# A change to a kernel

A Trainium2 kernel in raw Bass. Each change is traced through the code before it is run; then its result is given, and at the end why.

## The inputs

From the reference program:

~~~python
D_MODEL = 1024
BATCH = 1
SEQ = 256
DEPTH = 2
GRID_W = 64
CTX_LEN = 256
HEAD_DIM = 64
ROPE_THETA = 10000.0
NORM_EPS = 1e-6
NEG_INF = -1e30
A_HEADS = 8
A_KV_HEADS = 2
A_WINDOW = 128
A_BLOCK = 128
B_HEADS = 8
NA_ROWS = 8
NA_COLS = 16
NA_COL_BLOCK = 16
NA_BAND = 32
C_HEADS = 4
C_VDIM = 2 * HEAD_DIM
C_BLOCK = 128
PEER_HEADS = 8
PEER_KEYS = 128
PEER_TOPK = 16
PEER_QDIM = 256
N_EXPERTS = PEER_KEYS * PEER_KEYS
PEER_CHUNK = 128
A_Q_W = A_HEADS * HEAD_DIM
A_KV_W = A_KV_HEADS * HEAD_DIM
B_W = B_HEADS * HEAD_DIM
C_QK_W = C_HEADS * 2 * HEAD_DIM
C_V_W = C_HEADS * C_VDIM
IN_SPLITS = (A_Q_W, A_KV_W, A_KV_W, B_W, B_W, B_W, C_QK_W, C_QK_W, C_V_W, D_MODEL, D_MODEL, D_MODEL)
IN_W = 6912
kernel_name = "hybrid_dit_gqa_natten_diffattn_peer"
_drawn_inputs = setup_inputs
def setup_inputs(seed: int = 0) -> dict:
    key = jax.random.key(seed)
    ks = jax.random.split(key, 24)
    D = D_MODEL
    def nrm(k, shape, s):
        return jax.random.normal(k, shape, jnp.float32) * s
    return {
        "x": nrm(ks[0], (BATCH, SEQ, D), 1.0),
        "c": nrm(ks[1], (BATCH, D), 1.0),
        "ctx": nrm(ks[2], (BATCH, CTX_LEN, D), 1.0),
        "c_ctx": nrm(ks[3], (D,), 1.0),
        "w_mod": nrm(ks[4], (DEPTH, D, 6 * D), 0.5 * D ** -0.5),
        "b_mod": nrm(ks[5], (DEPTH, 6 * D), 0.01),
        "g_norm1": 1.0 + nrm(ks[6], (DEPTH, D), 0.05),
        "g_norm2": 1.0 + nrm(ks[7], (DEPTH, D), 0.05),
        "w_in": nrm(ks[8], (DEPTH, D, IN_W), D ** -0.5),
        "a_sink": nrm(ks[9], (DEPTH, A_HEADS), 0.5),
        "b_rpb": nrm(ks[10], (DEPTH, B_HEADS, 2 * NA_ROWS - 1, 2 * NA_COLS - 1), 0.1),
        "c_lambda": nrm(ks[11], (DEPTH, 4, HEAD_DIM), 0.1),
        "c_subln": 1.0 + nrm(ks[12], (DEPTH, C_V_W), 0.05),
        "w_branch_a": nrm(ks[13], (DEPTH, A_Q_W, D), A_Q_W ** -0.5),
        "w_branch_b": nrm(ks[14], (DEPTH, B_W, D), B_W ** -0.5),
        "w_branch_c": nrm(ks[15], (DEPTH, C_V_W, D), C_V_W ** -0.5),
        "w_out": nrm(ks[16], (DEPTH, D, D), D ** -0.5),
        "peer_wq": nrm(ks[17], (DEPTH, D, PEER_HEADS * PEER_QDIM), D ** -0.5),
        "peer_keys": nrm(ks[18], (DEPTH, PEER_HEADS, 2, PEER_KEYS, PEER_QDIM // 2), (PEER_QDIM // 2) ** -0.5),
        "peer_u": nrm(ks[19], (DEPTH, N_EXPERTS, D), D ** -0.5),
        "peer_v": nrm(ks[20], (DEPTH, N_EXPERTS, D), PEER_HEADS ** -0.5),
        "g_final": 1.0 + nrm(ks[21], (D,), 0.05),
    }
def setup_inputs(seed=0):
    import zlib
    import numpy as np
    out = dict(_drawn_inputs(seed))
    spreads = {}
    factors = {'b_mod': 3.599,
     'g_norm1': 3.926,
     'g_norm2': 2.738,
     'a_sink': 8.0,
     'b_rpb': 8.0,
     'c_lambda': 3.005,
     'c_subln': 4.996}
    for name, (base, spread) in spreads.items():
        noise = np.random.default_rng([zlib.crc32(name.encode()), seed]).standard_normal(out[name].shape)
        drawn = base * np.exp(spread * noise) if base else spread * noise
        out[name] = __import__('jax').numpy.asarray(drawn.astype(out[name].dtype))
    for name, factor in factors.items():
        out[name] = (out[name] * factor).astype(out[name].dtype)
    return out
~~~

## The kernel

This version passes the check below. Parts that the changes do not touch are left out, as marked.

~~~python
import math
from contextlib import ExitStack
import numpy as np
import concourse.bass as bass
from concourse import mybir
P = 128
D = 1024
DC = D // P
N_LAT = 256
N_CTX = 256
T = N_LAT + N_CTX
TT = T // P
DEPTH = 2
GRID_W = 64
HD = 64
KEYS = 128
# ... lines 17 to 22 left out
LAM_INIT = [0.8 - 0.6 * math.exp(-0.3 * l) for l in range(DEPTH)]
# ... lines 24 to 28 left out
QKV_PAIRS = 15
MERGE_PAIRS = 18
WOUT_PAIRS = 4
# ... lines 32 to 37 stand in the diff
NU = len(UNITS)
ROPED = [k for k, (name, _) in enumerate(UNITS) if name[0] != "b"]
UNIT_AT = {unit: k for k, unit in enumerate(UNITS)}
STREAMS = [[0, 1], [0]]
PASSES = [(0, 1), (0, 0), (1, 0)]
STEPS = [[(l, s, u, qt) for s in STREAMS[l] for u in range(12) for qt in range(2)] for l in range(DEPTH)]
STEP0 = [0, len(STEPS[0])]
BIASED = {}
for _l in range(DEPTH):
# ... lines 47 to 51 left out
def _number():
    at, dram = 0, 0
    def run(count, experts=None, again=None):
        nonlocal at, dram
        RUNS.append((at, count, experts, dram if again is None else again))
# ... lines 57 to 60 left out
    for half in range(2):
        MOD_AT[0].append(run(MOD_PAIRS // 2))
    for l in range(DEPTH):
        QKV_AT.append(run(QKV_PAIRS))
        MERGE_AT.append(run(MERGE_PAIRS))
        WOUT_AT.append(run(WOUT_PAIRS))
        first = dram
        for n, stream in enumerate([1, 0] if l == 0 else [0]):
            again = first if n else None
            WQ_AT.append(run(WQ_PAIRS, again=again))
            keys = [run(1, again=None if again is None else again + WQ_PAIRS)]
            if l == 0 and n == 0:
                MOD_AT[1].append(run(MOD_PAIRS // 2))
                keys.append(run(1, again=first + WQ_PAIRS))
                MOD_AT[1].append(run(MOD_PAIRS // 2))
            KEYS_AT.append(keys)
            UV_AT.append(run(KEYS, experts=l))
    return at, dram
TOTAL_PAIRS, DRAM_PAIRS = _number()
def is_experts(p):
    return any(at <= p < at + KEYS for at in UV_AT)
def through(p):
    return sum(is_experts(q) == is_experts(p) for q in range(p + 1))
C_G1, C_G2, C_BMOD, C_SUBLN = 0, DC, 2 * DC, 2 * DC + MOD_UNITS
C_LAYER = C_SUBLN + 4
# ... lines 86 to 95 stand in the diff
    ALU = mybir.AluOpType
    ACT = mybir.ActivationFunctionType
    AX = mybir.AxisListType
    ctx = ExitStack()
    with ctx:
        def sb(name, shape, dt=fp32):
            return ctx.enter_context(nc.sbuf_tensor(name, shape, dt))
        def sem(name):
            return ctx.enter_context(nc.semaphore(name))
        x = sb("x", [P, DC, T])
        h2 = sb("h2", [P, DC, N_LAT])
        ring = sb("ring", [P, RING, PAIR])
        small = sb("small", [P, C_ALL])
        const = sb("const", [P, K_ALL])
        cond = sb("cond", [P, DC, 2])
        modc = sb("modc", [P, MOD_UNITS, 2])
# ... lines 112 to 118 stand in the diff
        iota = const[:, K_IOTA:K_IOTA + P]
        rot = const[:, K_ROT:K_ROT + P]
# ... lines 121 to 125 left out
        mod_raw = sb("mod_raw", [P, MOD_UNITS, 2])
        with nc.sbuf_tensor("att", [P, 31744], fp32) as big:
# ... lines 128 to 141 left out
        rstd = big[:, o + 1024:o + 1536]
# ... lines 143 to 145 left out
        o += 4096
        bias = big[:, o:o + 1024].rearrange("p (b m k) -> p b m k", b=2, m=2)
# ... lines 148 to 155 stand in the diff
        v_lo = sb("v_lo", [P, 2, D], fp32r)
        h_hi = sb("h_hi", [P, DC, N_LAT], fp32r)
        h_lo = sb("h_lo", [P, DC, N_LAT], fp32r)
        w_hi = sb("w_hi", [P, 2, N_LAT], fp32r)
        w_lo = sb("w_lo", [P, 2, N_LAT], fp32r)
        gates = big[:, 0:ROWS * N_LAT].rearrange("p (i t) -> p i t", i=ROWS)
# ... lines 162 to 171 left out
        posf = big[:, o + 4352:o + 4608]
        hot = big[:, o + 4608:o + 6656].rearrange("p (h k i) -> p h k i", h=PH, k=TOPK)
# ... lines 174 to 182 stand in the diff
        inputs_in = sem("inputs_in")
        bias_arrived = [sem(f"bias_arrived{i}") for i in range(2)]
# ... lines 185 to 187 left out
        mod_cols_done = sem("mod_cols_done")
        mod_cols_copied = sem("mod_cols_copied")
# ... lines 190 to 196 stand in the diff
        sq_summed = sem("sq_summed")
        scaled = sem("scaled")
# ... lines 199 to 221 left out
        x_ready = sem("x_ready")
# ... lines 223 to 231 left out
        hot_j_ready = sem("hot_j_ready")
        hot_i_equal = sem("hot_i_equal")
        hot_i_ready = sem("hot_i_ready")
        hot_used = sem("hot_used")
# ... lines 236 to 244 left out
        gates_copied = sem("gates_copied")
        s_done = sem("s_done")
        gelu_done = sem("gelu_done")
        w_ready = sem("w_ready")
# ... lines 249 to 262 left out
        def norm_x(n):
            return [(0, 0, T), (8, N_LAT, T), (16, 0, N_LAT), (24, 0, T), (32, 0, N_LAT), (40, 0, N_LAT)][n]
        block = ctx.enter_context(nc.Block())
# ... lines 266 to 271 stand in the diff
                    sp.wait_ge(v_lo_ready if is_experts(held) else released, i * RING + through(held))
                sp.dma_start(ring[:, p % RING, :], src).then_inc(arrived[p % RING], 16)
            for p, count, experts, first in RUNS:
                def src(k):
                    return stream_in[first + k, :, :] if experts is None else experts_in[experts, k, :, :]
# ... lines 277 to 279 left out
                if rounds > 1:
                    with sp.Fori(0, rounds - 1) as i:
# ... lines 282 to 285 left out
            sp.wait_ge(out_ready, 1)
            sp.dma_start(out, h2[:, :, :]).then_inc(out_stored, 16)
            sp.wait_ge(out_stored, 16)
        @block.tensor
        def _(pe):
            mm = nc.tensor.matmul
            def mod(l, half, banks):
                p0 = MOD_AT[l][half]
                done = (2 * l + half) * (MOD_GROUPS // 2)
# ... lines 295 to 310 left out
                for u in range(MOD_UNITS // 2):
                    last = nc.tensor.transpose(ps[:, banks[0], 2 * u:2 * u + 2], mod_rows[:, u * P:(u + 1) * P],
                                               ident[0:2, 0:2])
                last.then_inc(mod_cols_done, 1)
            def sums(n):
                _, c0, c1 = norm_x(n)
# ... lines 317 to 382 left out
            def attention(l):
                steps = STEPS[l]
                def keys_of(s):
                    return (0, T) if s == 0 else (N_LAT, T)
                def scores(n):
                    _, s, u, qt = steps[n]
# ... lines 389 to 399 left out
                def transposes(n):
                    _, s, u, qt = steps[n]
                    a = STEP0[l] + n
                    k0, k1 = keys_of(s)
                    pe.wait_ge(prob_ready, a + 1)
                    if a >= 1:
                        pe.wait_ge(probt_copied, a)
                    for m in range(2 if u < 8 else 1):
                        for t in range((k1 - k0) // P):
                            last = nc.tensor.transpose(ps[:, 4 + m, t * P:(t + 1) * P],
                                                       prob[:, a % 2, m, t * P:(t + 1) * P], ident)
                    last.then_inc(probt_done, 1)
                def values(n):
                    _, s, u, qt = steps[n]
                    a = STEP0[l] + n
                    k0, k1 = keys_of(s)
                    nt = (k1 - k0) // P
                    pe.wait_ge(probt_copied, a + 1)
                    if a >= 2:
                        pe.wait_ge(y_copied, a - 1)
                    y = ps[:, 6 + a % 2, 0:P]
                    for m in range(2 if u < 8 else 1):
                        for t in range(nt):
                            tile = k0 // P + t
                            if u < 4:
                                v, rows = va[:, tile, 64 * m:64 * m + 64], slice(64 * m, 64 * m + 64)
                            elif u < 8:
                                c0 = 128 * (u - 4) + 64 * m
                                v, rows = vb[:, tile, c0:c0 + 64], slice(64 * m, 64 * m + 64)
                            else:
                                v, rows = vc[:, tile, 128 * (u - 8):128 * (u - 7)], slice(0, 128)
                            last = mm(y[rows, :], v, probt[:, a % 2, m, t * P:(t + 1) * P],
                                      start=(t == 0), stop=(t == nt - 1))
                    last.then_inc(y_done, 1)
                pe.wait_ge(roped, (l + 1) * len(ROPED))
                pe.wait_ge(v_copied, 9 * (l + 1))
# ... lines 436 to 445 stand in the diff
                    g = 4 * l + h
                    pe.wait_ge(cn_sq, g + 1)
# ... lines 448 to 496 left out
            def peer(r):
                p0 = WQ_AT[r]
                pe.wait_ge(h_ready, (1, 2, 4)[r] * DC + DC)
                for u in range(16):
# ... lines 501 to 504 left out
                    for c in range(DC):
                        last = mm(ps[:, u % 4, 0:N_LAT], block_of(p0, u * DC + c), h2[:, c, :],
# ... lines 507 to 528 left out
                    last.then_inc(pickt_done, 1)
                pe.wait_ge(pickt_copied, 2 * (r + 1))
                pe.wait_ge(h_lo_ready, r + 1)
# ... lines 532 to 554 stand in the diff
                            pe.wait_ge(w_full_ready, i * 4 + (n0 + k - 3))
                        for c in range(DC):
                            cols = slice(c * P, (c + 1) * P)
# ... lines 558 to 562 left out
                    def expert_values(i, k):
                        pe.wait_ge(v_lo_ready, i * 4 + (n0 + k + 1))
                        pe.wait_ge(w_ready, i * 4 + (n0 + k + 1))
                        for tt in range(2):
                            toks = slice(tt * P, (tt + 1) * P)
                            for w, v in ((w_hi, v_hi), (w_hi, v_lo), (w_lo, v_hi)):
                                for d in range(2):
                                    last = mm(ps[:, 4 + 2 * tt + d, :], w[:, k % 2, toks],
# ... lines 571 to 576 left out
                    with pe.Fori(1, ROWS // 4) as i:
# ... lines 578 to 583 left out
                    expert_values(ROWS // 4 - 1, 3)
# ... lines 585 to 587 left out
                for c in range(DC):
                    if c == 0:
                        pe.wait_ge(acc_copied, 4 * (r + 1))
                    for tt in range(2):
                        o = (c % 2) * 256 + tt * P
# ... lines 593 to 599 stand in the diff
                sums((0, 3)[l])
                if l == 0:
# ... lines 602 to 615 left out
        def _(act):
            act.dma_start(const[:, :], const_in_dram).then_inc(inputs_in, 16)
            act.dma_start(x[:, :, :], x_in).then_inc(inputs_in, 16)
            order = [0]
            def link(ins):
                order[0] += 1
                ins.then_inc(act_order, 1)
                act.wait_ge(act_order, order[0])
            def root(at, w):
                act.wait_ge(inverse_ready, at + 1)
                nc.scalar.activation(rstd[:, 0:w], rstd[:, 0:w], ACT.Sqrt).then_inc(root_ready, 1)
            def squares(n):
                need, c0, c1 = norm_x(n)
                if need:
                    act.wait_ge(x_ready, need)
# ... lines 631 to 637 left out
            def mod_half(l, half, banks):
                done = (2 * l + half) * (MOD_GROUPS // 2)
                for g in range(MOD_GROUPS // 2):
                    act.wait_ge(mod_group_done, done + g + 1)
                    if g == 0 and done:
                        act.wait_ge(mod_cols_done, 2 * l + half)
                    nc.scalar.activation(mod_rows[:, g * 512:(g + 1) * 512], ps[0:2, banks[g % 2], :], ACT.Copy)\
                        .then_inc(mod_row_copied, 1)
                act.wait_ge(mod_cols_done, 2 * l + half + 1)
                first = half * MOD_UNITS // 2
                if l and half == 0:
# ... lines 649 to 652 left out
            def shifts(n, l, kind, streams, dst):
                for c in range(DC):
                    act.wait_ge(scaled, n * DC + c + 1)
                    for at, s in enumerate(streams):
# ... lines 657 to 670 stand in the diff
                    mod_half(0, 1, (6, 7))
                    root(root_at(0), T)
                shifts((0, 3)[l], l, 0, [0, 1], h1)
                for k, (name, u) in enumerate(UNITS):
                    w = N_LAT if (l == DEPTH - 1 and name[1] == "q") else T
                    act.wait_ge(proj_done, l * NU + k + 1)
                    nc.scalar.activation(feat[:, k, 0:w], ps[:, k % 4, 0:w], ACT.Copy,
                                         scale=HD ** -0.5 if name[1] == "q" else 1.0).then_inc(proj_copied, 1)
                steps = STEPS[l]
                def exps(i):
                    _, s, u, qt = steps[i]
# ... lines 682 to 686 left out
                    st = stat[:, a % 2, :]
                    if u < 4:
                        nc.scalar.activation(st[:, 6:8], st[:, 10:12], ACT.Exp)
                    for m in range(2):
                        last = nc.scalar.activation(prob[:, a % 2, m, 0:nk], ps[:, 2 * (a % 2) + m, 0:nk], ACT.Exp,
                                                    bias=st[:, 2 + m:3 + m], accum_out=st[:, 4 + m:5 + m])
                    last.then_inc(exp_ready, 1)
                def copy_probt(i):
                    _, s, u, qt = steps[i]
# ... lines 696 to 704 left out
                for i in range(len(steps)):
                    if i + 1 < len(steps):
                        exps(i + 1)
                    copy_probt(i)
                act.wait_ge(y_copied, STEP0[l] + len(steps))
# ... lines 710 to 723 left out
                for r, (pl, s) in enumerate(PASSES):
# ... lines 725 to 727 left out
                    shifts((1, 2, 4)[r], l, 3, [s], h2)
# ... lines 729 to 732 left out
                    nc.scalar.activation(h_hi[:, :, :], h2[:, :, :], ACT.Copy).then_inc(h_hi_ready, 1)
                    def split_u(i, m):
                        wait_pair(act, UV_AT[r] + m, i)
                        if not isinstance(i, int) or i * 4 + r * KEYS + m >= 2:
                            act.wait_ge(s_done, i * 4 + (r * KEYS + m - 1))
                        nc.scalar.activation(u_hi[:, m % 2, :], ring[:, (UV_AT[r] + m) % RING, 0:D], ACT.Copy)\
                            .then_inc(u_hi_ready, 1)
                    def split_v(i, m):
                        if not isinstance(i, int) or i * 4 + r * KEYS + m >= 2:
                            act.wait_ge(values_done, i * 4 + (r * KEYS + m - 1))
                        nc.scalar.activation(v_hi[:, m % 2, :], ring[:, (UV_AT[r] + m) % RING, D:2 * D], ACT.Copy)\
                            .then_inc(v_hi_ready, 1)
                    def pick_exps(tt):
                        act.wait_ge(topd_ready, 2 * r + tt + 1)
                        nc.scalar.activation(ex, tv, ACT.Exp).then_inc(topexp_ready, 1)
# ... lines 748 to 757 left out
                    for tt in range(2):
                        act.wait_ge(pickt_done, 2 * r + tt + 1)
                        nc.scalar.activation(pickt[:, :, tt * P:(tt + 1) * P],
# ... lines 761 to 779 stand in the diff
                            nc.scalar.activation(ps[:, k, 0:N_LAT], ps[:, k, 0:N_LAT], ACT.Gelu)\
                                .then_inc(gelu_done, 1)
                            m = half * ROWS + k
# ... lines 783 to 786 left out
                        with act.Fori(0, ROWS // 4 - 1) as i:
                            for k in range(4):
                                tile(i, k)
                        for k in range(4):
                            tile(ROWS // 4 - 1, k, 4 - k if half == HALVES - 1 else KEYS)
# ... lines 792 to 797 left out
        def _(pool):
            for l in range(DEPTH):
                for a, b in BIASED.items():
# ... lines 801 to 808 left out
                    pool.dma_start(bias[:, b % 2, :, :], bias_in[l, u // 2, u % 2, :, :, :])\
                        .then_inc(bias_arrived[b % 2], 16)
                for r, (pl, s) in enumerate(PASSES):
# ... lines 812 to 826 stand in the diff
            v = nc.vector
            order = [0]
            def link(ins):
                order[0] += 1
                ins.then_inc(dve_order, 1)
                dve.wait_ge(dve_order, order[0])
            def inverse_root(at, src, dst, count):
                link(v.tensor_scalar(dst, src, 1.0 / count, EPS, ALU.mult, ALU.add))
                v.reciprocal(dst, dst).then_inc(inverse_ready, 1)
                dve.wait_ge(root_ready, at + 1)
            def norm(n, gain, streams, dst):
                need, c0, c1 = norm_x(n)
                dve.wait_ge(sq_summed, (n + 1) * DC)
                inverse_root(root_at(n), ps[:, 0, 0:c1 - c0], rstd[:, 0:c1 - c0], D)
                for c in range(DC):
                    for at, s in enumerate(streams):
                        cols = slice(at * N_LAT, (at + 1) * N_LAT)
# ... lines 844 to 861 stand in the diff
                for kind, gcol, dst in ((1, C_G1, a1), (4, C_G2, a2)):
                    last = v.scalar_tensor_tensor(dst[:, :, :], modc[:, kind * DC:(kind + 1) * DC, :], 1.0,
                                                  small[:, base + gcol:base + gcol + DC].unsqueeze(2)
                                                  .to_broadcast([P, DC, 2]), ALU.add, ALU.mult)
                last.then_inc(mod_ready, 1)
                dve.wait_ge(mod_ready, l + 1)
            def rope(l):
                for r, k in enumerate(ROPED):
# ... lines 870 to 873 left out
                    v.tensor_tensor(t, ps[:, 4 + g % 2, 0:N_LAT], sin, ALU.mult)
                    link(v.tensor_tensor(f, f, cos, ALU.mult))
                    v.tensor_tensor(f, f, t, ALU.add).then_inc(roped, 1)
# ... lines 877 to 882 left out
            def attention(l):
                steps = STEPS[l]
                sinks = small[:, C_SINK + 8 * l:C_SINK + 8 * (l + 1)]
                def maxima(i):
                    _, s, u, qt = steps[i]
                    a = STEP0[l] + i
                    nk = T if s == 0 else N_CTX
                    st = stat[:, a % 2, :]
                    b = 2 * (a % 2)
                    dve.wait_ge(scores_done, a + 1)
                    if s == 0 and u < 8:
                        if u < 4:
                            add = mask[:, qt, :].unsqueeze(1).to_broadcast([P, 2, N_LAT])
                        else:
                            tile = BIASED[a]
                            dve.wait_ge(bias_arrived[tile % 2], 16 * (tile // 2 + 1))
                            add = bias[:, tile % 2, :, :]
                        link(v.tensor_tensor(ps[:, b:b + 2, 0:N_LAT], ps[:, b:b + 2, 0:N_LAT], add, ALU.add))
                    link(v.tensor_reduce(st[:, 0:2], ps[:, b:b + 2, 0:nk], AX.X, ALU.max))
                    if u < 4:
                        link(v.tensor_tensor(st[:, 0:2], st[:, 0:2], sinks[:, 2 * u:2 * u + 2], ALU.max))
                        v.tensor_tensor(st[:, 10:12], sinks[:, 2 * u:2 * u + 2], st[:, 0:2], ALU.subtract)
                    v.tensor_scalar(st[:, 2:4], st[:, 0:2], -1.0, None, ALU.mult).then_inc(max_ready, 1)
                def normalise(i):
                    _, s, u, qt = steps[i]
                    a = STEP0[l] + i
                    nk = T if s == 0 else N_CTX
                    st = stat[:, a % 2, :]
                    dve.wait_ge(exp_ready, a + 1)
                    if u < 4:
                        link(v.tensor_tensor(st[:, 4:6], st[:, 4:6], st[:, 6:8], ALU.add))
                    link(v.reciprocal(st[:, 8:10], st[:, 4:6]))
                    p0, p1 = prob[:, a % 2, 0, 0:nk], prob[:, a % 2, 1, 0:nk]
                    if u < 8:
# ... lines 917 to 923 stand in the diff
                    a = STEP0[l] + i
                    dve.wait_ge(y_done, a + 1)
                    t0 = s * N_LAT + qt * P
                    v.tensor_copy(yt[:, u, t0:t0 + P], ps[:, 6 + a % 2, 0:P]).then_inc(y_copied, 1)
                maxima(0)
                for i in range(len(steps)):
# ... lines 930 to 937 stand in the diff
                for h in range(4):
                    dve.wait_ge(cn_sum, 4 * l + h + 1)
                    inverse_root(root_at(l=l, h=h), ps[:, h, 0:n], rstd[:, 0:n], P)
                    link(v.scalar_tensor_tensor(yt[:, 8 + h, 0:n], yt[:, 8 + h, 0:n],
                                                small[:, l * C_LAYER + C_SUBLN + h:l * C_LAYER + C_SUBLN + h + 1],
                                                rstd[:, 0:n], ALU.mult, ALU.mult))
                    v.tensor_scalar(yt[:, 8 + h, 0:n], yt[:, 8 + h, 0:n], 1.0 - LAM_INIT[l], None, ALU.mult)\
                        .then_inc(cn_ready, 1)
            def merge(l):
                n = T if len(STREAMS[l]) == 2 else N_LAT
                for j in range(DC):
                    for b in range(3):
# ... lines 950 to 954 left out
                        v.tensor_tensor(dst, ps[:, (2 * g + 1) % 8, 0:n], sig[:, g % 2, 0:n], ALU.mult)\
                            .then_inc(prod_done, 1)
                        if b:
                            dve.wait_ge(prod_done, m + 1)
                            add = v.tensor_tensor(mt[:, j, 0:n], mt[:, j, 0:n], dst, ALU.add)
                            if b == 1:
                                link(add)
                            else:
                                add.then_inc(m_ready, 1)
                for j in range(DC):
                    dve.wait_ge(wout_done, DC * l + j + 1)
                    for at, s in enumerate(STREAMS[l]):
                        cols = slice(at * N_LAT, (at + 1) * N_LAT)
                        last = v.scalar_tensor_tensor(x[:, j, cols], ps[:, j, cols], modc[:, 2 * DC + j, s:s + 1],
                                                      x[:, j, cols], ALU.mult, ALU.add)
                    last.then_inc(x_ready, 1)
            def top16(srcs, values, indices):
                for q in range(0, len(srcs), 4):
                    four = range(q, q + 4)
                    size = 1024 // 4
                    for u in four:
                        last = v.max(values[u][:, 0:8], srcs[u])
                    link(last)
                    for u in four:
                        w = work[:, (u - q) * size:(u - q) * size + srcs[u].shape[-1]]
                        last = v.match_replace(w, values[u][:, 0:8], srcs[u], USED)
                    link(last)
                    for u in four:
                        w = work[:, (u - q) * size:(u - q) * size + srcs[u].shape[-1]]
                        last = v.max(values[u][:, 8:16], w)
                    link(last)
                    for u in four:
                        w = work[:, (u - q) * size:(u - q) * size + srcs[u].shape[-1]]
                        v.max_index(indices[u][:, 0:8], values[u][:, 0:8], srcs[u])
                        last = v.max_index(indices[u][:, 8:16], values[u][:, 8:16], w)
                link(last)
            def picks_of(r, tt):
# ... lines 992 to 999 left out
                link(v.tensor_tensor(cand.rearrange("p h (i j) -> p h i j", i=TOPK), first, second, ALU.add))
# ... lines 1001 to 1005 left out
                link(v.tensor_scalar(pos2[:, HK:2 * HK], pos, 15, None, ALU.bitwise_and))
                v.tensor_tensor(tv, tv, exs[:, 8:16].unsqueeze(2).to_broadcast([P, PH, TOPK]), ALU.subtract)\
                    .then_inc(topd_ready, 1)
                link(v.tensor_copy(posf, pos2))
                steps16 = iota[:, 0:TOPK].unsqueeze(1).unsqueeze(1).to_broadcast([P, PH, TOPK, TOPK])
                halves = sif.rearrange("p (h w) k -> p h w k", w=2)
                for w in range(2):
                    at = posf[:, w * HK:(w + 1) * HK].rearrange("p (h k) -> p h k", h=PH)
                    link(v.tensor_tensor(hot, steps16, at.unsqueeze(3).to_broadcast([P, PH, TOPK, TOPK]),
                                         ALU.is_equal))
                    link(v.tensor_tensor(hot, hot, halves[:, :, w, :].unsqueeze(2)
                                         .to_broadcast([P, PH, TOPK, TOPK]), ALU.mult))
                    link(v.tensor_reduce(picks[:, tt, w, :].rearrange("p (h k) -> p h k", h=PH), hot, AX.X, ALU.add))
                dve.wait_ge(topexp_ready, 2 * r + tt + 1)
                link(v.tensor_reduce(exs[:, 0:8], ex, AX.X, ALU.add))
                link(v.reciprocal(exs[:, 8:16], exs[:, 0:8]))
                v.tensor_tensor(picks[:, tt, 2, :].rearrange("p (h k) -> p h k", h=PH), ex,
                                exs[:, 8:16].unsqueeze(2).to_broadcast([P, PH, TOPK]), ALU.mult)\
                    .then_inc(picks_ready, 1)
            def peer(r, l, s):
                dve.wait_ge(h_hi_ready, r + 1)
                v.tensor_tensor(h_lo[:, :, :], h2[:, :, :], h_hi[:, :, :], ALU.subtract).then_inc(h_lo_ready, 1)
                def split_u(i, m):
                    dve.wait_ge(u_hi_ready, i * 4 + (r * KEYS + m + 1))
                    v.tensor_tensor(u_lo[:, m % 2, :], ring[:, (UV_AT[r] + m) % RING, 0:D], u_hi[:, m % 2, :],
                                    ALU.subtract).then_inc(u_lo_ready, 1)
                def split_v(i, m):
                    dve.wait_ge(v_hi_ready, i * 4 + (r * KEYS + m + 1))
                    v.tensor_tensor(v_lo[:, m % 2, :], ring[:, (UV_AT[r] + m) % RING, D:2 * D], v_hi[:, m % 2, :],
                                    ALU.subtract).then_inc(v_lo_ready, 1)
                for tt in range(2):
                    picks_of(r, tt)
                split_u(0, 0)
                split_u(0, 1)
# ... lines 1040 to 1051 stand in the diff
                                        ALU.is_equal).then_inc(hot_i_equal, 1)
# ... lines 1053 to 1064 stand in the diff
                        v.tensor_tensor(wfull[:, k % 2, :], ps[:, k, 0:N_LAT], gates[:, i * 4 + k, :], ALU.mult)\
                            .then_inc(w_full_ready, 1)
                        if not isinstance(i, int) or i * 4 + n >= 2:
                            dve.wait_ge(values_done, i * 4 + (n - 1))
                        dve.wait_ge(w_full_ready, i * 4 + (n + 1))
                        v.tensor_copy(w_hi[:, k % 2, :], wfull[:, k % 2, :]).then_inc(w_hi_ready, 1)
                        dve.wait_ge(w_hi_ready, i * 4 + (n + 1))
                        v.tensor_tensor(w_lo[:, k % 2, :], wfull[:, k % 2, :], w_hi[:, k % 2, :], ALU.subtract)\
                            .then_inc(w_ready, 1)
                        m = half * ROWS + k
# ... lines 1075 to 1080 left out
                    with dve.Fori(1, ROWS // 4 - 1) as i:
                        for k in range(4):
                            tile(i, k)
                    for k in range(4):
                        tile(ROWS // 4 - 1, k, 4 - k if half == HALVES - 1 else KEYS)
                for c in range(DC):
                    dve.wait_ge(outt_done, DC // 2 * r + c // 2 + 1)
                    o = (c % 2) * 256
# ... lines 1089 to 1095 stand in the diff
                rope(l)
                attention(l)
                head_norm(l)
                merge(l)
                for r, (pl, s) in enumerate(PASSES):
                    if pl == l:
                        norm((1, 2, 4)[r], a2, [s], h2)
                        peer(r, l, s)
            dve.wait_ge(sq_summed, 6 * DC)
            inverse_root(root_at(5), ps[:, 0, 0:N_LAT], rstd[:, 0:N_LAT], D)
            for c in range(DC):
                last = v.scalar_tensor_tensor(h2[:, c, :], x[:, c, 0:N_LAT], small[:, C_GF + c:C_GF + c + 1],
                                              rstd[:, 0:N_LAT], ALU.mult, ALU.mult)
            last.then_inc(out_ready, 1)
IN_SPLITS = (512, 128, 128, 512, 512, 512, 512, 512, 512, 1024, 1024, 1024)
def blocks(w):
    return w.reshape(-1, P, P).transpose(1, 0, 2)
def head_order():
    return np.concatenate([np.arange(h * HD, (h + 1) * HD) for u in range(4) for h in (u, u + 4)])
def wide(w):
    n = w.shape[1] // 512
    return w.reshape(DC, P, n, 4, P).transpose(1, 2, 0, 3, 4).reshape(P, n * DC * 4, P)
def pairs(parts):
    whole = np.concatenate(parts, axis=1)
    return whole.reshape(P, -1, BLOCKS * P).transpose(1, 0, 2)
def weight_stream(w_in, wa, wb, wc, w_out, wq, keys):
    at = np.concatenate([[0], np.cumsum(IN_SPLITS)])
# ... lines 1123 to 1125 left out
    which = {"aq": 0, "ak": 1, "bq": 3, "bk": 4, "cq": 6, "ck": 7}
    out = [blocks(part[which[name]][:, u * P:(u + 1) * P]) for name, u in UNITS]
    out.append(blocks(part[2]))
    for i in (5, 8):
        out.append(wide(part[i]))
    for j in range(DC):
        cols = slice(j * P, (j + 1) * P)
        for gate, branch in ((9, wa), (10, wb), (11, wc)):
            out += [blocks(part[gate][:, cols]), blocks(branch[:, cols])]
    out += [blocks(w_out[:, j * P:(j + 1) * P]) for j in range(DC)]
    out += [blocks(wq[:, u * P:(u + 1) * P]) for u in range(16)]
    out.append(keys.reshape(16, KEYS, P).transpose(2, 0, 1))
    return pairs(out)
def expert_pairs(u, v):
    ut = u.reshape(DEPTH, KEYS, KEYS, DC, P).transpose(0, 1, 4, 3, 2).reshape(DEPTH, KEYS, P, D)
    return np.concatenate([ut, v.reshape(DEPTH, KEYS, KEYS, D)], axis=3)
def bias_tiles(rpb):
    t = np.arange(N_LAT)
    row, col = t // GRID_W, t % GRID_W
    start = np.clip(col - 8, 0, GRID_W - 16)
    inside = (col[None, :] >= start[:, None]) & (col[None, :] < start[:, None] + 16)
    dr = row[None, :] - row[:, None] + 7
    dc = np.clip(col[None, :] - col[:, None], -15, 15) + 15
    n = rpb.shape[2] * rpb.shape[3]
    padded = np.concatenate([rpb.reshape(DEPTH, 8, n), np.full((DEPTH, 8, 1), NEG, rpb.dtype)], axis=2)
    full = padded[:, :, np.where(inside, dr * rpb.shape[3] + dc, n)]
    return np.ascontiguousarray(full.reshape(DEPTH, 4, 2, 2, P, N_LAT).transpose(0, 1, 3, 4, 2, 5))
def columns(v):
    return v.reshape(-1, P).T
def constants():
    out = np.zeros((P, K_ALL), np.float32)
    out[:, K_IDENT:K_IDENT + P] = np.eye(P)
    out[:, K_ONES:K_ONES + P] = 1.0
    out[:, K_IOTA:K_IOTA + P] = np.arange(P)
    for f in range(P):
        if f % HD < HD // 2:
            out[f + HD // 2, K_ROT + f] = -1.0
        else:
            out[f - HD // 2, K_ROT + f] = 1.0
    t = np.arange(N_LAT)
    n_freq = HD // 4
    inv = np.float32(10000.0) ** (-np.arange(n_freq, dtype=np.float32) / np.float32(n_freq))
    ang = np.concatenate([(t // GRID_W).astype(np.float32)[:, None] * inv,
                          (t % GRID_W).astype(np.float32)[:, None] * inv], axis=1)
    f = np.arange(P) % (HD // 2)
    out[:, K_COS:K_COS + N_LAT] = np.cos(ang).T[f]
    out[:, K_SIN:K_SIN + N_LAT] = np.sin(ang).T[f]
    far = np.abs(t[:, None] - t[None, :]) > 128
    out[:, K_MASK:K_MASK + 512] = np.where(far, NEG, 0.0).reshape(2, P, N_LAT).transpose(1, 0, 2).reshape(P, 512)
    return out
def kernel(**inputs):
    import concourse.bacc as bacc
    from concourse.bass_utils import run_bass_kernel_spmd
    a = {k: np.asarray(v) for k, v in inputs.items()}
    def feature_major(m):
        return m.T.reshape(DC, P, -1).transpose(1, 0, 2)
    x = np.ascontiguousarray(np.concatenate([feature_major(a["x"][0]), feature_major(a["ctx"][0])], axis=2))
    small = []
    for l in range(DEPTH):
# ... lines 1185 to 1191 stand in the diff
    stream = np.concatenate([mods[0], layers[0], mods[1], layers[1]], axis=0)
    assert stream.shape[0] == DRAM_PAIRS
# ... lines 1194 to 1199 stand in the diff
        "experts_in": expert_pairs(a["peer_u"], a["peer_v"]),
    }
# ... lines 1202 to 1205 left out
    build(nc, *args, out)
    res = run_bass_kernel_spmd(nc, [arrays], core_ids=[0])
    got = res.results[0]["out"]
    return np.ascontiguousarray(got.transpose(2, 1, 0).reshape(1, N_LAT, D))
~~~

## The check

Each version is built for the chip and then run in the instruction-level simulator with its race detector on. The run must end, and the outputs must be finite and agree with the reference within bounds. A version can fail by a data race, a semaphore race, a deadlock, NaN or inf, wrong values, a read of memory that it has not written, or a refusal by the build. The simulator fills memory that was never written with NaN and refuses most reads of bytes that still belong to an earlier tile.

## Change 1, to the kernel above

~~~diff
--- before.py
+++ after.py
@@ -32,6 +32,8 @@
 WQ_PAIRS = 8
 HALVES = 2
 ROWS = KEYS // HALVES
+HOT = 4
+GROUPS = N_LAT // 8
 MOD_GROUPS = 6 * D // 512
 UNITS = ([("aq", u) for u in range(4)] + [("ak", 0)] + [("bq", u) for u in range(4)] + [("bk", u) for u in range(4)]
          + [("cq", u) for u in range(4)] + [("ck", u) for u in range(4)])
@@ -86,10 +88,9 @@
 C_GF = DEPTH * C_LAYER
 C_COND = C_GF + DC
 C_SINK = C_COND + 2 * DC
-C_LAM = C_SINK + DEPTH * 8
-C_ALL = C_LAM + DEPTH * 4 * HD
+C_ALL = C_SINK + DEPTH * 8
 K_IDENT, K_ONES, K_IOTA, K_ROT, K_ZERO, K_COS, K_SIN, K_MASK, K_ALL = 0, 128, 256, 384, 512, 640, 896, 1152, 1664
-def build(nc, x_in, small_in, const_in_dram, bias_in, stream_in, experts_in, out):
+def build(nc, x_in, small_in, lambda_in, const_in_dram, bias_in, stream_in, experts_in, out):
     fp32 = mybir.dt.float32
     fp32r = mybir.dt.float32r
     u32 = mybir.dt.uint32
@@ -112,7 +113,7 @@
         a1 = sb("a1", [P, DC, 2])
         a2 = sb("a2", [P, DC, 2])
         stat = sb("stat", [P, 2, 12])
-        lam = sb("lam", [P, 8])
+        lam = sb("lam", [P, 12])
         ps = ctx.enter_context(nc.psum_tensor("ps", [P, 8, 512], fp32))
         ident = const[:, K_IDENT:K_IDENT + P]
         ones = const[:, K_ONES:K_ONES + P]
@@ -148,8 +149,7 @@
         mt = big[:, 0:DC * T].rearrange("p (c t) -> p c t", c=DC)
         big = sb("gate_region", [P, ROWS * N_LAT])
         pickt = sb("pickt", [P, 3, N_LAT])
-        hots = sb("hots", [P, 3072])
-        wfull = sb("wfull", [P, 2, N_LAT])
+        hots = sb("hots", [P, HOT * 8 * (ROWS + KEYS)])
         u_hi = sb("u_hi", [P, 2, D], fp32r)
         u_lo = sb("u_lo", [P, 2, D], fp32r)
         v_hi = sb("v_hi", [P, 2, D], fp32r)
@@ -174,9 +174,10 @@
         ex = big[:, o + 6656:o + 6784].rearrange("p (h k) -> p h k", h=PH)
         exs = big[:, o + 6784:o + 6800]
         picks = big[:, o + 6912:o + 7680].rearrange("p (b w k) -> p b w k", b=2, w=3)
-        hot_i = hots[:, 0:1024].rearrange("p (b q i) -> p b q i", b=2, q=8)
-        hot_j = hots[:, 1024:3072].rearrange("p (b q j) -> p b q j", b=2, q=8)
-        mod_rows = hots[0:2, :]
+        hot_i = hots[:, 0:HOT * 8 * ROWS].rearrange("p (b q i) -> p b q i", b=HOT, q=8)
+        hot_j = hots[:, HOT * 8 * ROWS:].rearrange("p (b q j) -> p b q j", b=HOT, q=8)
+        wfull = hots[:, 0:2 * N_LAT].rearrange("p (b t) -> p b t", b=2)
+        mod_rows = hots[0:2, 0:6 * D // 2]
         accs = hots[:, 0:2048].rearrange("p (b d) -> p b d", b=2)
         arrived = [sem(f"arrived{i}") for i in range(RING)]
         released = sem("released")
@@ -190,7 +191,6 @@
         mod_ready = sem("mod_ready")
         lam_dots = sem("lam_dots")
         lam_exps = sem("lam_exps")
-        lam_ready = sem("lam_ready")
         sq_ready = sem("sq_ready")
         inverse_ready = sem("inverse_ready")
         root_ready = sem("root_ready")
@@ -266,6 +266,7 @@
         @block.sync
         def _(sp):
             sp.dma_start(small[:, :], small_in).then_inc(inputs_in, 16)
+            sp.dma_start(h2[:, 0:DEPTH, :], lambda_in).then_inc(inputs_in, 16)
             def load(p, src, i=0):
                 if p >= RING:
                     held = p - RING
@@ -436,10 +437,12 @@
                 scores(0)
                 scores(1)
                 for n in range(len(steps)):
-                    transposes(n)
                     if n + 2 < len(steps):
                         scores(n + 2)
-                    values(n)
+                    transposes(n)
+                    if n >= 1:
+                        values(n - 1)
+                values(len(steps) - 1)
             def head_norm(l):
                 n = T if len(STREAMS[l]) == 2 else N_LAT
                 for h in range(4):
@@ -532,23 +535,23 @@
                 for b in range(4):
                     mm(ps[:, 4 + b, :], zero, finite, start=True, stop=False)
                 for half in range(HALVES):
-                    g0 = (r * HALVES + half) * 32
+                    g0 = (r * HALVES + half) * GROUPS
                     n0 = (r * HALVES + half) * ROWS
                     def gate_group(i, k):
-                        pe.wait_ge(hot_j_ready, i * 2 + (g0 + k + 1))
-                        pe.wait_ge(hot_i_ready, i * 2 + (g0 + k + 1))
-                        if not isinstance(i, int) or g0 + k >= 2:
-                            pe.wait_ge(gates_copied, i * 2 + (g0 + k - 1))
+                        pe.wait_ge(hot_j_ready, i * HOT + (g0 + k + 1))
+                        pe.wait_ge(hot_i_ready, i * HOT + (g0 + k + 1))
+                        if not isinstance(i, int) or g0 + k >= HOT:
+                            pe.wait_ge(gates_copied, i * HOT + (g0 + k + 1 - HOT))
                         for q in range(8):
                             last = mm(ps[:, k, q * ROWS:(q + 1) * ROWS], hot_j[:, k, q, :], hot_i[:, k, q, :],
                                       start=True, stop=True)
                         last.then_inc(hot_used, 1)
-                    for k in range(2):
+                    for k in range(HOT):
                         gate_group(0, k)
-                    with pe.Fori(1, 16) as i:
-                        for k in range(2):
+                    with pe.Fori(1, GROUPS // HOT) as i:
+                        for k in range(HOT):
                             gate_group(i, k)
-                    pe.wait_ge(gates_copied, g0 + 32)
+                    pe.wait_ge(gates_copied, g0 + GROUPS)
                     def expert_scores(i, k):
                         pe.wait_ge(u_lo_ready, i * 4 + (n0 + k + 1))
                         if not isinstance(i, int) or n0 + k >= 4:
@@ -593,7 +596,7 @@
                         last = nc.tensor.transpose(ps[:, c // 2, o:o + P], accs[:, tt, c * P:(c + 1) * P], ident)
                     if c % 2 == 1:
                         last.then_inc(outt_done, 1)
-            pe.wait_ge(inputs_in, 48)
+            pe.wait_ge(inputs_in, 64)
             pe.wait_ge(cond_ready, 1)
             n = 0
             for l in range(DEPTH):
@@ -657,14 +660,14 @@
                         o = dst[:, c, at * N_LAT:(at + 1) * N_LAT]
                         last = nc.scalar.activation(o, o, ACT.Identity, bias=modc[:, kind * DC + c, s:s + 1])
                     last.then_inc(h_ready, 1)
-            act.wait_ge(inputs_in, 48)
+            act.wait_ge(inputs_in, 64)
             nc.scalar.activation(cond[:, :, :], small[:, C_COND:C_COND + 2 * DC].rearrange("p (c s) -> p c s", s=2),
                                  ACT.Silu).then_inc(cond_ready, 1)
+            act.wait_ge(lam_dots, 1)
+            nc.scalar.activation(lam[:, 4:8], lam[:, 0:4], ACT.Exp).then_inc(lam_exps, 1)
             for l in range(DEPTH):
                 streams = STREAMS[l]
                 n = T if len(streams) == 2 else N_LAT
-                act.wait_ge(lam_dots, l + 1)
-                nc.scalar.activation(lam[:, 2:4], lam[:, 0:2], ACT.Exp).then_inc(lam_exps, 1)
                 squares((0, 3)[l])
                 if l == 0:
                     mod_half(0, 0, (6, 7))
@@ -761,19 +764,17 @@
                                              ps[:, 4 * (1 - tt), 0:3 * P].rearrange("p (w t) -> p w t", w=3),
                                              ACT.Copy).then_inc(pickt_copied, 1)
                     for half in range(HALVES):
-                        g0 = (r * HALVES + half) * 32
+                        g0 = (r * HALVES + half) * GROUPS
                         n0 = (r * HALVES + half) * ROWS
                         def copy_gates(i, k):
-                            act.wait_ge(hot_used, i * 2 + (g0 + k + 1))
-                            nc.scalar.activation(gates[:, :, bass.ds(i * 16 + k * 8, 8)],
+                            act.wait_ge(hot_used, i * HOT + (g0 + k + 1))
+                            nc.scalar.activation(gates[:, :, bass.ds(i * (8 * HOT) + k * 8, 8)],
                                                  ps[:, k, :].rearrange("p (q i) -> p i q", q=8),
                                                  ACT.Copy).then_inc(gates_copied, 1)
                         if half:
                             act.wait_ge(w_full_ready, n0)
-                        for k in range(2):
-                            copy_gates(0, k)
-                        with act.Fori(1, 16) as i:
-                            for k in range(2):
+                        with act.Fori(0, GROUPS // HOT) as i:
+                            for k in range(HOT):
                                 copy_gates(i, k)
                         def tile(i, k, left=KEYS):
                             act.wait_ge(s_done, i * 4 + (n0 + k + 1))
@@ -812,15 +813,15 @@
                     if pl != l:
                         continue
                     for half in range(HALVES):
-                        g0 = (r * HALVES + half) * 32
+                        g0 = (r * HALVES + half) * GROUPS
                         def weigh(i, k):
-                            pool.wait_ge(hot_i_equal, i * 2 + (g0 + k + 1))
-                            gate = pickt[:, 2, bass.ds(i * 16 + k * 8, 8)]
+                            pool.wait_ge(hot_i_equal, i * HOT + (g0 + k + 1))
+                            gate = pickt[:, 2, bass.ds(i * (8 * HOT) + k * 8, 8)]
                             nc.gpsimd.tensor_tensor(hot_i[:, k, :, :], hot_i[:, k, :, :],
                                                     gate.unsqueeze(2).to_broadcast([P, 8, ROWS]), ALU.mult)\
                                 .then_inc(hot_i_ready, 1)
-                        with pool.Fori(0, 16) as i:
-                            for k in range(2):
+                        with pool.Fori(0, GROUPS // HOT) as i:
+                            for k in range(HOT):
                                 weigh(i, k)
         @block.vector
         def _(dve):
@@ -844,18 +845,25 @@
                         last = v.scalar_tensor_tensor(dst[:, c, cols], x[:, c, c0 + at * N_LAT:c0 + (at + 1) * N_LAT],
                                                       gain[:, c, s:s + 1], rstd[:, cols], ALU.mult, ALU.mult)
                     last.then_inc(scaled, 1)
+            def lambdas():
+                for l in range(DEPTH):
+                    for d in range(2):
+                        o = 2 * d * HD
+                        last = v.tensor_tensor_reduce(out=rstd[:, o + l * HD:o + (l + 1) * HD], in0=h2[:, l, o:o + HD],
+                                                      in1=h2[:, l, o + HD:o + 2 * HD], scale=1.0, scalar=0.0,
+                                                      op0=ALU.mult, op1=ALU.add,
+                                                      accum_out=lam[:, 2 * l + d:2 * l + d + 1])
+                last.then_inc(lam_dots, 1)
+                dve.wait_ge(lam_exps, 1)
+                for l in range(DEPTH):
+                    minus = lam[:, 8 + l:9 + l]
+                    link(v.tensor_tensor(minus, lam[:, 5 + 2 * l:6 + 2 * l], lam[:, 4 + 2 * l:5 + 2 * l], ALU.subtract))
+                    link(v.tensor_scalar(minus, minus, -LAM_INIT[l], None, ALU.add))
             def modulation(l):
                 base = l * C_LAYER
-                sm = small[:, C_LAM + l * 4 * HD:C_LAM + (l + 1) * 4 * HD]
-                for d in range(2):
-                    last = v.tensor_tensor_reduce(out=rstd[:, d * HD:(d + 1) * HD], in0=sm[:, 2 * d * HD:(2 * d + 1) * HD],
-                                                  in1=sm[:, (2 * d + 1) * HD:(2 * d + 2) * HD], scale=1.0, scalar=0.0,
-                                                  op0=ALU.mult, op1=ALU.add, accum_out=lam[:, d:d + 1])
-                last.then_inc(lam_dots, 1)
-                dve.wait_ge(lam_exps, l + 1)
-                link(v.tensor_tensor(lam[:, 4:5], lam[:, 3:4], lam[:, 2:3], ALU.subtract))
-                v.tensor_scalar(lam[:, 5:6], lam[:, 4:5], -LAM_INIT[l], None, ALU.add).then_inc(lam_ready, 1)
                 dve.wait_ge(mod_cols_copied, 2 * (l + 1))
+                if l:
+                    dve.wait_ge(x_ready, norm_x(3)[0])
                 link(v.tensor_tensor(modc[:, :, :], mod_raw[:, :, :],
                                      small[:, base + C_BMOD:base + C_BMOD + MOD_UNITS].unsqueeze(2)
                                      .to_broadcast([P, MOD_UNITS, 2]), ALU.add))
@@ -917,7 +925,7 @@
                         v.tensor_scalar(p0, p0, st[:, 8:9], None, ALU.mult)
                         v.tensor_scalar(p1, p1, st[:, 9:10], None, ALU.mult).then_inc(prob_ready, 1)
                     else:
-                        link(v.tensor_scalar(p1, p1, st[:, 9:10], lam[:, 5:6], ALU.mult, ALU.mult))
+                        link(v.tensor_scalar(p1, p1, st[:, 9:10], lam[:, 8 + l:9 + l], ALU.mult, ALU.mult))
                         v.scalar_tensor_tensor(p0, p0, st[:, 8:9], p1, ALU.mult, ALU.add).then_inc(prob_ready, 1)
                 def copy_y(i):
                     _, s, u, qt = steps[i]
@@ -930,8 +938,9 @@
                     if i + 1 < len(steps):
                         maxima(i + 1)
                     normalise(i)
-                    if i >= 1:
-                        copy_y(i - 1)
+                    if i >= 2:
+                        copy_y(i - 2)
+                copy_y(len(steps) - 2)
                 copy_y(len(steps) - 1)
             def head_norm(l):
                 n = T if len(STREAMS[l]) == 2 else N_LAT
@@ -1040,12 +1049,12 @@
                 split_v(0, 0)
                 dve.wait_ge(pickt_copied, 2 * (r + 1))
                 for half in range(HALVES):
-                    g0 = (r * HALVES + half) * 32
+                    g0 = (r * HALVES + half) * GROUPS
                     n0 = (r * HALVES + half) * ROWS
                     def rows(i, k):
-                        if not isinstance(i, int) or g0 + k >= 2:
-                            dve.wait_ge(hot_used, i * 2 + (g0 + k - 1))
-                        toks = bass.ds(i * 16 + k * 8, 8)
+                        if not isinstance(i, int) or g0 + k >= HOT:
+                            dve.wait_ge(hot_used, i * HOT + (g0 + k + 1 - HOT))
+                        toks = bass.ds(i * (8 * HOT) + k * 8, 8)
                         v.tensor_tensor(hot_i[:, k, :, :],
                                         iota[:, half * ROWS:(half + 1) * ROWS].unsqueeze(1).to_broadcast([P, 8, ROWS]),
                                         pickt[:, 0, toks].unsqueeze(2).to_broadcast([P, 8, ROWS]),
@@ -1053,12 +1062,14 @@
                         v.tensor_tensor(hot_j[:, k, :, :], iota.unsqueeze(1).to_broadcast([P, 8, KEYS]),
                                         pickt[:, 1, toks].unsqueeze(2).to_broadcast([P, 8, KEYS]),
                                         ALU.is_equal).then_inc(hot_j_ready, 1)
-                    for k in range(2):
+                    if n0:
+                        dve.wait_ge(w_ready, n0)
+                    for k in range(HOT):
                         rows(0, k)
-                    with dve.Fori(1, 16) as i:
-                        for k in range(2):
+                    with dve.Fori(1, GROUPS // HOT) as i:
+                        for k in range(HOT):
                             rows(i, k)
-                    dve.wait_ge(gates_copied, g0 + 32)
+                    dve.wait_ge(gates_copied, g0 + GROUPS)
                     def tile(i, k, left=KEYS):
                         n = n0 + k
                         dve.wait_ge(gelu_done, i * 4 + (n + 1))
@@ -1089,7 +1100,8 @@
                     cols = slice(s * N_LAT, (s + 1) * N_LAT)
                     v.scalar_tensor_tensor(x[:, c, cols], ps[:, c // 2, o:o + N_LAT], modc[:, 5 * DC + c, s:s + 1],
                                            x[:, c, cols], ALU.mult, ALU.add).then_inc(x_ready, 1)
-            dve.wait_ge(inputs_in, 48)
+            dve.wait_ge(inputs_in, 64)
+            lambdas()
             for l in range(DEPTH):
                 modulation(l)
                 norm((0, 3)[l], a1, [0, 1], h1)
@@ -1185,7 +1197,7 @@
         small += [columns(a["g_norm1"][l]), columns(a["g_norm2"][l]), columns(a["b_mod"][l]), columns(a["c_subln"][l])]
     small += [columns(a["g_final"]), np.stack([columns(a["c"][0]), columns(a["c_ctx"])], axis=2).reshape(P, 2 * DC)]
     sinks = a["a_sink"].reshape(DEPTH, 2, 4).transpose(0, 2, 1).reshape(1, DEPTH * 8)
-    small += [np.repeat(sinks, P, axis=0), np.repeat(a["c_lambda"].reshape(1, -1), P, axis=0)]
+    small.append(np.repeat(sinks, P, axis=0))
     mods = [pairs([wide(w)]) for w in a["w_mod"]]
     layers = [weight_stream(*[a[n][l] for n in (
         "w_in", "w_branch_a", "w_branch_b", "w_branch_c", "w_out", "peer_wq", "peer_keys")]) for l in range(DEPTH)]
@@ -1194,6 +1206,7 @@
     arrays = {
         "x_in": x,
         "small_in": np.ascontiguousarray(np.concatenate(small, axis=1)),
+        "lambda_in": np.repeat(a["c_lambda"].reshape(1, DEPTH, 4 * HD), P, axis=0),
         "const_in": constants(),
         "bias_in": bias_tiles(a["b_rpb"]),
         "stream_in": stream,
~~~

### Trace

1. The hunks, in order:
- New constants HOT=4, GROUPS=32.
- `small` loses 512 columns; `build` gains `lambda_in`; `lam` becomes 12 wide.
- `hots` grows to 4*8*192 = 6144 columns. `wfull` becomes a view of `hots[:, 0:512]`, and `mod_rows` is cut to 3072 columns.
- `lam_ready` goes.
- SP loads `lambda_in` into `h2[:, 0:2, :]`; `inputs_in` waits become 64.
- PE attention order changes: scores(n+2), transposes(n), values(n-1).
- Gate groups use four slots and banks 0 to 3 on PE, ACT, Pool and DVE.
- ACT computes one Exp over `lam[:, 0:4]`.
- DVE gets `lambdas()`, an `x_ready` wait in `modulation`, a later `copy_y`, and a `w_ready` wait before `rows`.
- The host packs `lambda_in`.

2. Inputs. Is every DMA counted? `small` and `h2` come from SP, `const` and `x` from ACT: 4*16 = 64. PE, ACT and DVE wait for the full 64, so the Trainium skill's warning on intermediate DMA counts does not bite. `lambda_in` is [128, 2, 256], and so is `h2[:, 0:2, :]`. The dict order x, small, lambda, const matches the signature; the lines that build `args` are left out.

3. Lambda arithmetic. For d=0, o=0: row 0 times row 1. For d=1, o=128: row 2 times row 3. Scratch in `rstd` is 0:64, 64:128, 128:192, 192:256, all disjoint. Sums go to `lam[:, 2l+d]`. ACT writes `lam[:, 4:8]` after `lam_dots` 1. DVE waits `lam_exps` 1, then takes lam[5+2l] - lam[4+2l] and subtracts LAM_INIT[l], as before. Both ops are linked. Attention reads `lam[:, 8+l]`. The first later write of `h2` is norm(1), after these reads.

4. The old round trip through ACT in `modulation(1)` also showed that earlier DVE work on `modc` was complete. Is that lost? The new `dve.wait_ge(x_ready, norm_x(3)[0])` waits 24. Increments by then: merge 8, peer(0) 8, peer(1) 8 = 24, each on an instruction that reads `modc`. ACT's shifts of pass 1 precede `h_hi_ready` 2, which DVE waited for. No `modc` read stays open, and 24 is reachable. ACT's squares(3) lost its `lam_dots` 2 wait but has `x_ready` 24.

5. Hot slots. hot_i has 4*8*64 = 2048 columns, hot_j 4*8*128 = 4096, together 6144. Eight trips of four make 32 groups. Last trip, i=7, k=3: tokens 224+24 = 248 to 256. Slot reuse for group j needs group j-4 consumed, count j-3. DVE waits `hot_used, i*4 + (g0+k-3)`, which is that. At i=1, k=0, g0=0 it waits 1. At half 1, k=0 it waits 29. PE waits `gates_copied` with the same number before it rewrites bank k. ACT waits j+1 and Pool waits `hot_i_equal` j+1. No cycle: the first four groups need nothing still to come.

6. PSUM banks. Groups now also write banks 2 and 3. Who last read them? At half 1 it is DVE, reading `ps[:, k, 0:N_LAT]` in tiles 60 to 63. PE has passed `expert_values(15, 3)`, which waits for `w_ready` n0+64, posted after those reads. At half 0 PE waits `pickt_copied` 2(r+1); that copy follows the pick transposes, which need DVE's picks and so its earlier reads. Banks 4 to 7 hold the accumulators and are not touched. No two engines meet on one bank.

7. `wfull` now lies on hot_i slot 0 (columns 0:512). Half 0: the first tile writes it after DVE waits `gates_copied, g0 + GROUPS`. That implies hot_used for all groups, so Pool's writes and PE's reads are finished. Half 1: `rows(0, 0)` overwrites it after `dve.wait_ge(w_ready, n0)`, n0=64; the 64th `w_ready` is on the last subtract that reads `wfull`. For r=1, n0=128 also matches. `accs` overlays it too: the PE sums copied there come from matmuls that waited for `w_ready`. The exact wait in the ACT copy is left out, but it must follow the final sums. PE's reads of `accs` end before `outt_done`, which DVE waits for.

8. Other overlays. The "att" tensor is released before the peer buffers are allocated, so they share addresses. The start of `hots` stays at 16384+768 = 17152 and `mod_rows` keeps its place. u_hi onward moves up by 2560 columns. Might norm scratch now meet a live buffer? Each squares(n) waits for all of the previous stream's x updates, which follow the last PE work of that peer. u_lo is written by DVE after `sq_summed` and after its own `rstd` reads. The layer 1 bias DMA lands in att memory under changed neighbours (v_lo instead of h_hi by a likely layout). Its wait is in the left-out Pool lines. This stays a residual risk.

9. Space. PAIR is 2048 floats, since v sits at D:2D. Peer buffers: 16384+768+6144+8192+4096+1024 = 36608 columns = 146432 bytes. Fixed: x 16384, h2 8192, small 176*4 = 704, const 6656, cond 64, modc 384, a1 and a2 128, stat 96, lam 48, mod_raw 384, total 33040. With a ring of 4 (RING is left out, but the `i * 4` counts beside `i * RING` fit it), 32768. Sum 212240, against about 212,800 usable (the Trainium skill's SBUF page gives about 208 KiB). It fits by about 600 bytes, and padding lam costs only 16. Moving lambda out of `small` is what makes it fit.

10. Attention order. Can it lock? PE trip n: scores(n+2) needs the exp of step n (its own wait is left out), given by ACT one trip earlier. transposes(n) needs `prob_ready` n+1, and DVE's normalise(n) needs the exp of step n and follows maxima(n+1), whose scores were issued on PE in trip n-1. values(n-1) needs `y_copied` of step n-3. DVE does copy_y(n-3) in its trip n-1, before normalise(n), and its y_done came from PE trip n-2. Trip 0: no values. Trip 1: values(0), a=0, no y wait. At the end of layer 0, step 47's values need the copy of 45, done in DVE trip 47. DVE then copies 46 and 47. All counts advance in order.

11. Attention buffers. y alternates between banks 6 and 7; values(a) waits for `y_copied` a-1. probt slot a%2 is rewritten by copy_probt(a) after `probt_done` a+1. PE issued values(a-2) before transposes(a), and the Trainium skill's TensorE page says matmuls complete in program order. Safe even without a separate wait. Scores(n+2) used to follow the `prob_ready` wait of step n; now it relies on its own wait over banks 2(a%2), which the printed lines do not show.

12. Weighing. No printed line produces a fault. The riskiest new access is `wfull` over hot_i slot 0, closed by `gates_copied, g0 + GROUPS` one way and `w_ready, n0` the other. What remains rests on unprinted waits in scores and the bias DMA, and on a tight SBUF total. The forecast is that it passes.

Verdict before the run: it passes the check (chance of passing: 80 in 100).

### Result

The version passed the check.

## Why change 1 passed

A near version failed with a data race:

~~~text
RaceCondition: Single-core race (core 0)
WRITE(att) without proper synchronization with prior op WRITE(att) which is DVE instruction #1, but this WRITE is only synchronized with DVE instructions through #0.
Prior Instruction I-10031 : DVE TENSOR_TENSOR_REDUCE wait:S[inputs_in]>=64 out=[dt.float32@att_set+26624:[[31744, 128], [1, 64]], dt.float32@lam_set:[[12, 128], [1, 1]]] in=[dt.float32@h2_set:[[2048, 128], [1, 64]], dt.float32@h2_set+64:[[2048, 128], [1, 64]], 0, 1] isa_opcode=174 verify=True op_name=TENSOR_TENSOR_REDUCE rd1_en=True subdim=0 shape=CustomDveShape.TTSS imm2=0.0 row=1 perf_max=0 stateful=False 
[cut]
~~~

From that version to this one:

~~~diff
--- before.py
+++ after.py
@@ -850,5 +850,5 @@
                     for d in range(2):
                         o = 2 * d * HD
-                        last = v.tensor_tensor_reduce(out=rstd[:, d * HD:(d + 1) * HD], in0=h2[:, l, o:o + HD],
+                        last = v.tensor_tensor_reduce(out=rstd[:, o + l * HD:o + (l + 1) * HD], in0=h2[:, l, o:o + HD],
                                                       in1=h2[:, l, o + HD:o + 2 * HD], scale=1.0, scalar=0.0,
                                                       op0=ALU.mult, op1=ALU.add,
@@ -863,4 +863,6 @@
                 base = l * C_LAYER
                 dve.wait_ge(mod_cols_copied, 2 * (l + 1))
+                if l:
+                    dve.wait_ge(x_ready, norm_x(3)[0])
                 link(v.tensor_tensor(modc[:, :, :], mod_raw[:, :, :],
                                      small[:, base + C_BMOD:base + C_BMOD + MOD_UNITS].unsqueeze(2)
@@ -1061,4 +1063,6 @@
                                         pickt[:, 1, toks].unsqueeze(2).to_broadcast([P, 8, KEYS]),
                                         ALU.is_equal).then_inc(hot_j_ready, 1)
+                    if n0:
+                        dve.wait_ge(w_ready, n0)
                     for k in range(HOT):
                         rows(0, k)
~~~

All four `tensor_tensor_reduce` calls in `lambdas()` now run back to back on DVE, and no wait separates them. Each writes an elementwise product that nothing reads. The passing version places it at `rstd[:, o + l * HD:o + (l + 1) * HD]` with `o = 2 * d * HD`. The ranges are 0:64 and 128:192 for layer 0, and 64:128 and 192:256 for layer 1, so no two calls share a byte. The sums go to four separate columns of `lam`, and ACT reads them after `lam_dots` 1.

The near version wrote `rstd[:, d * HD:(d + 1) * HD]`, without `l`. Layer 1 then rewrote 0:64 and 64:128. The message names DVE instruction #1, which writes 64 columns at `att_set+26624` and reads h2 at 0 and 64. That is the call for l=0, d=0. The later writer is cut off; likely it is the call for l=1, d=0. The message supplies the rule for DVE: a second DVE write to the same bytes needs synchronization with the earlier one, even on the same engine.

In the kernel before the change the same `d * HD` scratch was safe. Each layer's pair was followed by `dve.wait_ge(lam_exps, l + 1)`, reached only through that layer's `lam_dots` increment.

On a chip. No chip run of this version is shown, and a pass in the simulator leaves that open.

The trace in hindsight. The forecast was right. Step 3 covers the reported race: it wrote out the four scratch ranges and found them disjoint, which the near version's were not. The other two hunks of the repair add waits on `x_ready` and `w_ready`, which steps 4 and 7 rely on; the message shown does not concern them, and no run shown tests the kernel without them alone.

Step 1 is false in "`mod_rows` is cut to 3072 columns". It was already 3072 wide, as `hots[0:2, :]` of a 3072-column tensor, and `6 * D // 2` is 3072.

Step 9 took a ring of 4 from indirect evidence; its sum recounts to 212240 bytes, and the pass settles that the real layout fits. Steps 7, 8, 10 and 11 leaned in part on left-out waits (the ACT copy into `accs`, the bias DMA, `scores`). The pass settles those doubts for the simulator only.

To carry over. When per-layer work is gathered into one loop and the wait between layers goes with it, list the write range of every iteration, discarded elementwise outputs included, and check that no two overlap without a wait.
